# A change to a kernel

A Trainium2 kernel in Tile. Each change is traced through the code before it is run; then its result is given, and at the end why.

## The reference

~~~python
import math
import jax, jax.numpy as jnp
from jax import lax
import numpy as np
D_MODEL = 1024
BATCH = 1
SEQ = 512
DEPTH = 1
DEC_BATCH = 1
DEC_SEQ = 1024
PAST_LEN = 128
HEAD_DIM = 64
N_Q_HEADS = 8
N_KV_HEADS = 2
GROUP = N_Q_HEADS // N_KV_HEADS
ATTN_W = N_Q_HEADS * HEAD_DIM
KV_W = N_KV_HEADS * HEAD_DIM
POOL_WINDOWS = (2, 4, 8, 16)
POOL_CH = 128
POOL_W = POOL_CH * len(POOL_WINDOWS)
MIX_W = ATTN_W + POOL_W
IN_W = ATTN_W + 2 * KV_W + POOL_W
D_FF = 4 * D_MODEL
PLE_DIM = 256
GRID_W = 64
ROPE_THETA = 10000.0
ROPE_PAIRS = HEAD_DIM // 4
Q_BLOCK = 128
EPS = 1e-6
kernel_name = "hybrid_gqa_pool_encoder"
def _rmsnorm(x, g):
    xf = x.astype(jnp.float32)
    y = xf * lax.rsqrt(jnp.mean(xf * xf, axis=-1, keepdims=True) + EPS)
    return (y * g.astype(jnp.float32)).astype(x.dtype)
def _grid_angles(T):
    rows = T // GRID_W
    row = jnp.repeat(jnp.arange(rows, dtype=jnp.float32), GRID_W)
    col = jnp.tile(jnp.arange(GRID_W, dtype=jnp.float32), rows)
    inv_freq = ROPE_THETA ** (-jnp.arange(ROPE_PAIRS, dtype=jnp.float32) / ROPE_PAIRS)
    return row[:, None] * inv_freq[None, :], col[:, None] * inv_freq[None, :]
def _rope_half(x, ang):
    x1, x2 = x[..., :ROPE_PAIRS], x[..., ROPE_PAIRS:]
    c = jnp.cos(ang)[None, :, None, :]
    s = jnp.sin(ang)[None, :, None, :]
    return jnp.concatenate([x1 * c - x2 * s, x2 * c + x1 * s], axis=-1)
def _axial_rope(x, ang_row, ang_col):
    xf = x.astype(jnp.float32)
    half = HEAD_DIM // 2
    y = jnp.concatenate([_rope_half(xf[..., :half], ang_row),
                         _rope_half(xf[..., half:], ang_col)], axis=-1)
    return y.astype(x.dtype)
def _attention(q, k, v, q_g, k_g):
    B, T = q.shape[0], q.shape[1]
    ang_row, ang_col = _grid_angles(T)
    q = _axial_rope(_rmsnorm(q, q_g), ang_row, ang_col)
    k = _axial_rope(_rmsnorm(k, k_g), ang_row, ang_col)
    scale = 1.0 / math.sqrt(HEAD_DIM)
    nb = T // Q_BLOCK
    qb = q.reshape(B, nb, Q_BLOCK, N_KV_HEADS, GROUP, HEAD_DIM).transpose(1, 0, 2, 3, 4, 5)
    def block(qi):
        s = jnp.einsum('bqkgd,bskd->bkgqs', qi, k).astype(jnp.float32) * scale
        p = jax.nn.softmax(s, axis=-1).astype(v.dtype)
        return jnp.einsum('bkgqs,bskd->bqkgd', p, v)
    o = lax.map(block, qb)
    return o.transpose(1, 0, 2, 3, 4, 5).reshape(B, T, ATTN_W)
def _pool_mixer(u, w_pool, pool_scale):
    B, T, C = u.shape
    uf = u.astype(jnp.float32)
    cs = jnp.concatenate([jnp.zeros((B, 1, C), jnp.float32), jnp.cumsum(uf, axis=1)], axis=1)
    t = jnp.arange(T)
    outs = []
    for g, w in enumerate(POOL_WINDOWS):
        half = w // 2
        lo = jnp.clip(t - half, 0, T)
        hi = jnp.clip(t + half, 0, T)
        csg = cs[:, :, g * POOL_CH:(g + 1) * POOL_CH]
        win_sum = jnp.take(csg, hi, axis=1) - jnp.take(csg, lo, axis=1)
        mean = win_sum / (hi - lo).astype(jnp.float32)[None, :, None]
        outs.append(mean - uf[:, :, g * POOL_CH:(g + 1) * POOL_CH])
    d = jnp.stack(outs, axis=2).astype(u.dtype)
    y = jnp.einsum('btgc,gcd->btgd', d, w_pool).reshape(B, T, C)
    return y * pool_scale
def _layer(h, p_i, norm_mix_g, w_in, q_norm_g, k_norm_g, w_pool, pool_scale, w_out,
           norm_mlp_g, w_up, w_down, norm_ple_g, w_ple_gate, w_ple_proj):
    B, T, _ = h.shape
    a = _rmsnorm(h, norm_mix_g)
    z = a @ w_in
    q = z[..., :ATTN_W].reshape(B, T, N_Q_HEADS, HEAD_DIM)
    k = z[..., ATTN_W:ATTN_W + KV_W].reshape(B, T, N_KV_HEADS, HEAD_DIM)
    v = z[..., ATTN_W + KV_W:ATTN_W + 2 * KV_W].reshape(B, T, N_KV_HEADS, HEAD_DIM)
    u = z[..., ATTN_W + 2 * KV_W:]
    o_attn = _attention(q, k, v, q_norm_g, k_norm_g)
    o_pool = _pool_mixer(u, w_pool, pool_scale)
    h = h + jnp.concatenate([o_attn, o_pool], axis=-1) @ w_out
    m = _rmsnorm(h, norm_mlp_g)
    h = h + jnp.square(jax.nn.relu(m @ w_up)) @ w_down
    gate = jax.nn.sigmoid((_rmsnorm(h, norm_ple_g) @ w_ple_gate).astype(jnp.float32)).astype(h.dtype)
    h = h + gate * (p_i @ w_ple_proj)
    return h
def _trunk(x, p, norm_mix_g, w_in, q_norm_g, k_norm_g, w_pool, pool_scale, w_out,
           norm_mlp_g, w_up, w_down, norm_ple_g, w_ple_gate, w_ple_proj, final_norm_g):
    h = x
    for i in range(DEPTH):
        h = _layer(h, p[i], norm_mix_g[i], w_in[i], q_norm_g[i], k_norm_g[i], w_pool[i],
                   pool_scale[i], w_out[i], norm_mlp_g[i], w_up[i], w_down[i],
                   norm_ple_g[i], w_ple_gate[i], w_ple_proj[i])
    return _rmsnorm(h, final_norm_g)
def setup_inputs(seed: int = 0) -> dict:
    key = jax.random.key(seed)
    ks = jax.random.split(key, 20)
    f32 = jnp.float32
    def nrm(k, shape, scale):
        return jax.random.normal(k, shape, f32) * scale
    def gain(k, shape):
        return 1.0 + 0.05 * jax.random.normal(k, shape, f32)
    return {
        "x_prompt": nrm(ks[0], (BATCH, SEQ, D_MODEL), 1.0),
        "x_sample": nrm(ks[1], (DEC_BATCH, DEC_SEQ, D_MODEL), 1.0),
        "p_prompt": nrm(ks[2], (DEPTH, BATCH, SEQ, PLE_DIM), 1.0),
        "p_sample": nrm(ks[3], (DEPTH, DEC_BATCH, DEC_SEQ, PLE_DIM), 1.0),
        "norm_mix_g": gain(ks[4], (DEPTH, D_MODEL)),
        "w_in": nrm(ks[5], (DEPTH, D_MODEL, IN_W), D_MODEL ** -0.5),
        "q_norm_g": gain(ks[6], (DEPTH, HEAD_DIM)),
        "k_norm_g": gain(ks[7], (DEPTH, HEAD_DIM)),
        "w_pool": nrm(ks[8], (DEPTH, len(POOL_WINDOWS), POOL_CH, POOL_CH), POOL_CH ** -0.5),
        "pool_scale": gain(ks[9], (DEPTH, POOL_W)),
        "w_out": nrm(ks[10], (DEPTH, MIX_W, D_MODEL), MIX_W ** -0.5),
        "norm_mlp_g": gain(ks[11], (DEPTH, D_MODEL)),
        "w_up": nrm(ks[12], (DEPTH, D_MODEL, D_FF), D_MODEL ** -0.5),
        "w_down": nrm(ks[13], (DEPTH, D_FF, D_MODEL), D_FF ** -0.5),
        "norm_ple_g": gain(ks[14], (DEPTH, D_MODEL)),
        "w_ple_gate": nrm(ks[15], (DEPTH, D_MODEL, D_MODEL), D_MODEL ** -0.5),
        "w_ple_proj": nrm(ks[16], (DEPTH, PLE_DIM, D_MODEL), PLE_DIM ** -0.5),
        "final_norm_g": gain(ks[17], (D_MODEL,)),
    }
def reference(x_prompt, x_sample, p_prompt, p_sample, norm_mix_g, w_in, q_norm_g, k_norm_g,
              w_pool, pool_scale, w_out, norm_mlp_g, w_up, w_down, norm_ple_g, w_ple_gate,
              w_ple_proj, final_norm_g):
    y_prompt = _trunk(x_prompt, p_prompt, norm_mix_g, w_in, q_norm_g, k_norm_g, w_pool, pool_scale,
                      w_out, norm_mlp_g, w_up, w_down, norm_ple_g, w_ple_gate, w_ple_proj, final_norm_g)
    y_sample = _trunk(x_sample, p_sample, norm_mix_g, w_in, q_norm_g, k_norm_g, w_pool, pool_scale,
                      w_out, norm_mlp_g, w_up, w_down, norm_ple_g, w_ple_gate, w_ple_proj, final_norm_g)
    return (y_prompt, y_sample)
_drawn_inputs = setup_inputs
def setup_inputs(seed=0):
    import zlib
    import numpy as np
    out = dict(_drawn_inputs(seed))
    spreads = {}
    factors = {'q_norm_g': 8.0, 'k_norm_g': 8.0, 'norm_ple_g': 24.969}
    for name, (base, spread) in spreads.items():
        noise = np.random.default_rng([zlib.crc32(name.encode()), seed]).standard_normal(out[name].shape)
        drawn = base * np.exp(spread * noise) if base else spread * noise
        out[name] = __import__('jax').numpy.asarray(drawn.astype(out[name].dtype))
    for name, factor in factors.items():
        out[name] = (out[name] * factor).astype(out[name].dtype)
    return out
~~~

## The kernel

This version passes the check below. Parts that the changes do not touch are left out, as marked.

~~~python
import math
from collections import deque
from contextlib import ExitStack
import concourse.bass as bass
import concourse.tile as tile
from concourse import mybir
from concourse._compat import with_exitstack
F32 = mybir.dt.float32
F32R = mybir.dt.float32r
AF = mybir.ActivationFunctionType
ALU = mybir.AluOpType
AX = mybir.AxisListType
PSUM = bass.MemoryType.PSUM
DRAM = bass.MemoryType.DRAM
NOSYNC = mybir.DependencyInfo(mybir.DependencyClass.NoSync, mybir.DependencyReason.DATA)
P = 128
D = 1024
KD = D // P
EPS = 1e-6
NQ, NKV, HD = 8, 2, 64
NH = NQ + NKV
WINDOWS = (2, 4, 8, 16)
PAD = 8
SEQS = ((0, 8), (8, 4))
NT = 12
NF = 32
CH = 512
SLOT = 2 * (CH + 2 * PAD)
NSLOT = 49
@with_exitstack
def encoder_layer(ctx, tc, xT, xn, xr, pT, w1, w2, w_pool, w_out, w_up, w_down, w_gate, w_proj,
# ... lines 32 to 34 left out
    ve, sc, gp, sy = nc.vector, nc.scalar, nc.gpsimd, nc.sync
    class pe:
        @staticmethod
        def matmul(*a, **k):
            last_pe[0] = nc.tensor.matmul(*a, **k).ins
# ... lines 40 to 42 left out
    def load(dst, src):
        ins = sy.dma_start(dst, src).ins
        if last_pe[0] is not None:
            tc.add_manual_dep(ins, last_pe[0].name, NOSYNC, reason="not before its turn")
    def as32(ap):
        return ap.bitcast(F32)
    def flat(ap):
        return as32(ap).rearrange("p a b -> p (a b)" if len(ap.shape) == 3 else "p a b c -> p (a b c)")
    const = ctx.enter_context(tc.tile_pool(name="const", bufs=1))
    small = ctx.enter_context(tc.tile_pool(name="small", bufs=4))
    slots = ctx.enter_context(tc.tile_pool(name="slots", bufs=NSLOT))
    dram = ctx.enter_context(tc.tile_pool(name="dram", bufs=1, space=DRAM))
    pst = ctx.enter_context(tc.tile_pool(name="pst", bufs=2, space=PSUM))
    eng = mybir.EngineType
    ctx.enter_context(tc.manual_schedule(engines={eng.PE, eng.Activation, eng.DVE, eng.Pool}))
    def slot(shape, dt, name):
        n = math.prod(shape[1:])
        full = slots.tile([P, SLOT], dt, tag="s", name=name)
        v = full[:, 0:n]
        if len(shape) == 3:
            v = v.rearrange("p (a b) -> p a b", a=shape[1])
        elif len(shape) == 4:
            v = v.rearrange("p (a b c) -> p a b c", a=shape[1], b=shape[2])
        return v
    def tp_ps(name):
        return pst.tile([P, CH], F32, tag="tp", name=name)
    def psum_tags(**tags):
        pool = tc.alloc_tile_pool(name="ps_" + "_".join(tags), bufs=1, space=PSUM, reuse_waits="tile")
        def get(tag, name):
            return pool.tile([P, tags[tag][0] * CH], F32, tag=tag, name=name, bufs=tags[tag][1])
        return get, pool.release
    mhalf = const.tile([P, NH], F32, name="mhalf")
    gp.memset(mhalf, -0.5)
    def rstd_of(ss, eps, name, n=1):
        r = small.tile([P, NH], F32, tag="rstd", name=name, bufs=6)
# ... lines 78 to 80 left out
    def three(a, b):
        return ((a[0], b[0]), (a[0], b[1]), (a[1], b[0]))
    qs_d = [dram.tile([P, NQ * P], F32, name=f"qs_d{t}") for t in range(NT)]
    yT_d = [[dram.tile([P, D], F32, name=f"yT_d{c}_{g}") for g in range(4)] for c in range(3)]
    ps, ps_free = psum_tags(z=(3, 2))
    xt, W1, W2 = {}, {}, {}
    def load_x(t, parts=(slice(0, KD),)):
        raw = slot([P, KD, P], F32, f"xt{t}")
        for part in parts:
            load(raw[:, part], xT[t][:, part])
        return raw
    def split_x(t, raw, part=slice(0, KD)):
        if part.start == 0:
            xt[t] = [slot([P, KD, P], F32R, f"x{t}_{i}") for i in range(2)]
        hi, lo = (x[:, part] for x in xt[t])
        sc.copy(hi, raw[:, part])
        ve.tensor_tensor(lo, raw[:, part], as32(hi), op=ALU.subtract)
    def load_xn(t):
        nat = slot([P, D], F32, f"xn{t}")
        load(nat, xn[t * P:(t + 1) * P, :])
        return nat
    def stat_x(t, nat):
        ss = small.tile([P, 1], F32, tag="ss", name=f"ssx{t}")
        sc.activation(nat, nat, AF.Square, scale=1.0 / math.sqrt(D), accum_out=ss)
        rx[t] = rstd_of(ss, EPS, f"rx{t}")
    rx = {}
    w2raw = {}
    gmix_sb = const.tile([P, KD], F32, name="gmix_sb")
    def load_w(k):
        raw = slot([P, D], F32, f"w1r{k}")
# ... lines 111 to 133 left out
    for k in range(1, KD):
# ... lines 135 to 137 left out
        if k == 1:
            split_x(1, x1)
    n0, n1 = load_xn(0), load_xn(1)
    x2, n2 = load_x(2), load_xn(2)
    stat_x(0, n0)
    stat_x(1, n1)
    id_sb = const.tile([P, P], F32, name="id_sb")
    load(id_sb, ident)
    gple_sb = const.tile([P, KD], F32, name="gple_sb")
    load(gple_sb, g_ple)
    gmlp_sb = const.tile([P, KD], F32, name="gmlp_sb")
    load(gmlp_sb, g_mlp)
    gfin_sb = const.tile([P, KD], F32, name="gfin_sb")
    load(gfin_sb, g_fin)
    mean_sb = const.tile([P, P], F32R, name="mean_sb")
    gp.memset(as32(mean_sb), 1.0 / D)
    gp.tensor_scalar(mean_sb, as32(mean_sb), 1.0, 1.0, op0=ALU.mult, op1=ALU.mult)
    psc_sb = const.tile([P, 4], F32, name="psc_sb")
    load(psc_sb, p_scale)
    edge_sb = const.tile([P, 4, 2 * PAD], F32, name="edge_sb")
# ... lines 158 to 161 left out
    for nm, g in (("q", q_g), ("k", k_g)):
        graw = small.tile([P, HD], F32, tag="graw", name=f"g{nm}", bufs=2)
        load(graw, g)
        if nm == "k":
            gp.tensor_scalar(graw, graw, 8.0, None, op0=ALU.mult)
        tb = slot([P, 2, 8, HD], F32, f"tab{nm}")
        for i in range(2):
# ... lines 169 to 172 left out
            tab[nm, i] = tb[:, i]
    def transpose4(dst, src):
        for i in range(4):
            pe.transpose(dst[:, i * P:(i + 1) * P], src[:, i * P:(i + 1) * P], id_sb)
    zs = {}
    def mm_k(t, k):
        if k == 0:
            zs[t] = ps("z", f"z{t}")
        z = zs[t]
        for i, (x_, w_) in enumerate(((0, 0), (0, 1), (1, 0))):
            st, sp = (k == 0 and i == 0), (k == KD - 1 and i == 2)
            x = xt[t][x_][:, k, :]
            pe.matmul(z[:, 0:512], x, W1[k][w_][:, 0:512], start=st, stop=sp)
            pe.matmul(z[:, 512:1024], x, W1[k][w_][:, 512:1024], start=st, stop=sp)
            pe.matmul(z[:, 1024:1280], x, W2[k][w_], start=st, stop=sp)
    ks, vs, uT = {}, {}, {}
    def start_chunk(c):
        ks[c] = [slot([P, NKV, CH], F32R, f"ks{c}_{i}") for i in range(2)]
        vs[c] = slot([P, 4, NKV, P], F32R, f"vs{c}")
# ... lines 192 to 200 left out
    def evac(t, s):
        j = t - SEQS[s][0]
        c, b = t // 4, t % 4
        z = zs.pop(t)
        xt.pop(t)
        r = rx.pop(t)[:, 0:1]
        s1 = slot([P, D], F32, f"ea{t}")
        s2 = slot([P, D], F32, f"eb{t}")
        qz = s1[:, 0:NH * HD].rearrange("p (h d) -> p h d", h=NH)
        kd = s1[:, NH * HD:NH * HD + 256].rearrange("p (g e d) -> p g e d", g=NKV, e=2)
        un, qd = s2[:, 0:512], s2[:, 512:1024].rearrange("p (h d) -> p h d", h=NQ)
        sc.activation(un, z[:, 768:1280], AF.Copy, scale=r)
        sc.activation(s1[:, 0:NH * HD], z[:, 0:NH * HD], AF.Copy, scale=r)
        vsrc = z[:, 640:768].rearrange("p (g d) -> p g d", g=NKV)
        sc.activation(vs[c][:, b, :, 0:HD], vsrc, AF.Copy, scale=r)
        ve.scalar_tensor_tensor(vs[c][:, b, :, HD:P], vsrc, r, as32(vs[c][:, b, :, 0:HD]),
                                op0=ALU.mult, op1=ALU.subtract)
        a = slot([P, NH, HD], F32, f"ra{t}")
        ve.tensor_tensor(a, qz, qz, op=ALU.mult)
        hs = small.tile([P, NH], F32, tag="hs", name=f"hs{t}", bufs=2)
        ve.tensor_reduce(hs, a, axis=AX.X, op=ALU.add)
        hr = rstd_of(hs, HD * EPS, f"hr{t}", NH)
        ev[t] = (un, s2[:, 512:1024], s1[:, NH * HD:NH * HD + 256], (j, qz, a, qd, kd, hr))
    def rotary(t):
        j, qz, a, qd, kd, hr = ev[t][3]
        ve.tensor_tensor(qz, qz, hr.unsqueeze(2).to_broadcast([P, NH, HD]), op=ALU.mult)
        for dst, i in ((a, 0), (qz, 1)):
            ve.tensor_tensor(dst[:, 0:NQ], qz[:, 0:NQ],
                             tab["q", i][:, j, :].unsqueeze(1).to_broadcast([P, NQ, HD]), op=ALU.mult)
            ve.tensor_tensor(dst[:, NQ:NH], qz[:, NQ:NH],
                             tab["k", i][:, j, :].unsqueeze(1).to_broadcast([P, NKV, HD]), op=ALU.mult)
        ve.tensor_tensor(qd[:, :, 0:32], a[:, 0:NQ, 0:32], qz[:, 0:NQ, 32:64], op=ALU.subtract)
        ve.tensor_tensor(qd[:, :, 32:64], a[:, 0:NQ, 32:64], qz[:, 0:NQ, 0:32], op=ALU.add)
        def dup(ap):
            return ap.unsqueeze(2).to_broadcast([P, NKV, 2, 32])
        ve.tensor_tensor(kd[:, :, :, 0:32], dup(a[:, NQ:NH, 0:32]), dup(qz[:, NQ:NH, 32:64]), op=ALU.subtract)
        ve.tensor_tensor(kd[:, :, :, 32:64], dup(a[:, NQ:NH, 32:64]), dup(qz[:, NQ:NH, 0:32]), op=ALU.add)
    def turn_u(t):
        c, b = t // 4, t % 4
        if c not in uT:
            start_u(c)
        up = tp_ps(f"up{t}")
        transpose4(up, ev[t][0])
        upv = up.rearrange("p (i g t) -> p i g t", i=2, g=2)
        if t == 3:
            start_u(1)
        for i in range(2):
            sc.copy(uT[c][i][:, :, PAD + b * P:PAD + (b + 1) * P], upv[:, i])
            if t == 3:
                sc.copy(uT[1][i][:, :, 0:PAD], upv[:, i, :, P - PAD:P])
            if t == 4:
                sc.copy(uT[0][i][:, :, PAD + CH:], upv[:, i, :, 0:PAD])
    def turn_qk(t):
        c, b = t // 4, t % 4
        _, qd, kd, _ = ev.pop(t)
        qp = tp_ps(f"qp{t}")
        transpose4(qp, qd)
        kp = tp_ps(f"kp{t}")
        for i in range(NKV):
            pe.transpose(kp[:, i * P:(i + 1) * P], kd[:, i * P:(i + 1) * P], id_sb)
        qs = slot([P, 4, 2, P], F32R, f"qs{t}")
        qpv = qp.rearrange("p (i t) -> p i t", i=4)
        for e in range(2):
            h0, l0 = (0, HD) if e == 0 else (HD, 0)
            sc.copy(qs[h0:h0 + HD, :, e, :], qpv[h0:h0 + HD])
            ve.tensor_tensor(qs[l0:l0 + HD, :, e, :], qpv[h0:h0 + HD], as32(qs[h0:h0 + HD, :, e, :]),
                             op=ALU.subtract)
        sy.dma_start(qs_d[t], as32(qs).rearrange("p i e t -> p (i e t)"))
        kpv = kp[:, 0:NKV * P].rearrange("p (g t) -> p g t", g=NKV)
        kh, kl = ks[c]
        sc.copy(kh[:, :, b * P:(b + 1) * P], kpv)
        ve.tensor_tensor(kl[:, :, b * P:(b + 1) * P], kpv, as32(kh[:, :, b * P:(b + 1) * P]), op=ALU.subtract)
# ... lines 273 to 277 left out
    gp.tensor_tensor(wp[1], wpr, as32(wp[0]), op=ALU.subtract)
    def pool_window(c, g):
        w, W_ = WINDOWS[g], CH + 2 * PAD
        src = uT[c][g // 2][:, g % 2]
        ab = slot([P, 2, W_], F32, f"win{c}{g}")
        cur, oth = ab[:, 0], ab[:, 1]
        lo, hi, h = 1, W_, 1
        gp.tensor_tensor(cur[:, lo:hi], src[:, lo - 1:hi - 1], src[:, lo:hi], op=ALU.add)
        yield
        while 2 * h < w:
            lo, hi = lo + h, hi - h
            gp.tensor_tensor(oth[:, lo:hi], cur[:, lo - h:hi - h], cur[:, lo + h:hi + h], op=ALU.add)
            cur, oth, h = oth, cur, 2 * h
            yield
        for at, e, here in ((PAD, 0, c != 1), (PAD + CH - h, PAD, c != 0)):
            if here:
                gp.tensor_tensor(cur[:, at:at + h], cur[:, at:at + h], edge_sb[:, g, e:e + h], op=ALU.mult)
        dd = cur[:, PAD:PAD + CH]
        gp.tensor_scalar(dd, dd, 1.0 / w, 1.0, op0=ALU.mult, op1=ALU.mult)
        yield
        gp.tensor_tensor(dd, dd, src[:, PAD:PAD + CH], op=ALU.subtract)
        yield
        dhl = slot([P, 2, CH], F32R, f"dhl{c}{g}")
        gp.tensor_scalar(dhl[:, 0], dd, 1.0, 1.0, op0=ALU.mult, op1=ALU.mult)
        yield
        gp.tensor_tensor(dhl[:, 1], dd, as32(dhl[:, 0]), op=ALU.subtract)
        products.append((c, g, dhl))
    products, windows = [], deque()
    def pool_step():
        while windows:
            try:
                return next(windows[0])
            except StopIteration:
                windows.popleft()
                return
    def pool_product(c, g, dhl):
        py = tp_ps(f"py{c}{g}")
        for i, (w_, d_) in enumerate(three([w[:, g, :] for w in wp], [dhl[:, 0], dhl[:, 1]])):
            pe.matmul(py, w_, d_, start=i == 0, stop=i == 2)
        y = slot([P, 2, CH], F32R, f"y{c}{g}")
        sc.activation(y[:, 0], py, AF.Copy, scale=psc_sb[:, g:g + 1])
        ve.scalar_tensor_tensor(y[:, 1], py, psc_sb[:, g:g + 1], as32(y[:, 0]), op0=ALU.mult, op1=ALU.subtract)
        sy.dma_start(yT_d[c][g], flat(y))
    qsb = {}
    def load_q(t):
        qsb[t] = slot([P, NQ, P], F32R, f"qb{t}")
        load(as32(qsb[t]).rearrange("p h t -> p (h t)"), qs_d[t])
    start_chunk(0)
    mm_k(0, 0)
    for k in range(1, KD):
        mm_k(0, k)
        mm_k(1, k - 1)
    evac(0, 0)
    mm_k(1, KD - 1)
    evac(1, 0)
    split_x(2, x2)
    stat_x(2, n2)
    nxt = load_x(3), load_xn(3)
    rotary(0)
    for t in range(2, NT):
        if t % 4 == 0:
            start_chunk(t // 4)
        for k in range(KD):
            mm_k(t, k)
            if t == 2:
                if k == 0:
                    turn_u(0)
                if k == 3:
                    turn_qk(0)
            if k == 1:
                turn_u(t - 1)
            if k == 2 and t + 1 < NT:
                split_x(t + 1, nxt[0])
                stat_x(t + 1, nxt[1])
                if t + 2 < NT:
                    nxt = load_x(t + 2), load_xn(t + 2)
            if k == 3:
                rotary(t - 1)
            if k == 6:
                turn_qk(t - 1)
            if k == 2 and t in (5, 8):
                windows.extend(pool_window(t // 4 - 1, g) for g in range(4))
            if k == 4 and products:
                pool_product(*products.pop(0))
            if k > 1:
                pool_step()
            if t == NT - 1 and k == 5:
                load_q(0)
        evac(t, 0 if t < 8 else 1)
    ps_free()
    ps, ps_free = psum_tags(s=(2, 2), acc=(1, 2))
    fill = deque()
    WO = {}
    hT = {}
    def load_wo(k):
        WO[k] = slot([P, D], F32, f"wor{k}")
        load(WO[k], w_out[k * P:(k + 1) * P, :])
    def split_wo(k):
        raw, WO[k] = WO[k], [slot([P, D], F32R, f"wo{k}_{i}") for i in range(2)]
        sc.copy(WO[k][0], raw)
        gp.tensor_tensor(WO[k][1], raw, as32(WO[k][0]), op=ALU.subtract)
    class Unit:
        def __init__(self, s, t, g):
            self.s, self.t, self.g = s, t, g
            self.t0, self.n = SEQS[s]
            self.nc = self.n // 4
            self.id = f"{t}_{g}"
            self.sums = small.tile([P, 4, 2], F32, tag="sums", name=f"sums{self.id}", bufs=3)
            self.pr, self.S = {}, {}
            self.o = None
            self.pt = {}
        def score(self, j):
            hq, nch = self.g * 4 + j, self.nc
            S = ps("s", f"S{self.id}{j}")
            for c in range(nch):
                for i in range(2):
                    pe.matmul(S[:, c * CH:(c + 1) * CH], qsb[self.t][:, hq, :], ks[self.t0 // 4 + c][i][:, self.g, :],
                              start=i == 0, stop=i == 1)
            nm = small.tile([P, 1], F32, tag="nm", name=f"nm{self.id}{j}")
            ve.tensor_reduce(nm, S[:, :nch * CH], axis=AX.X, op=ALU.max, negate=True)
            self.S[j] = S, nm
        def soften(self, j):
            S, nm = self.S.pop(j)
            for c in range(self.nc):
                if j % 2 == 0:
                    self.pr[j // 2, c] = slot([P, 2, CH], F32, f"pr{self.id}{j}{c}")
                sc.activation(self.pr[j // 2, c][:, j % 2], S[:, c * CH:(c + 1) * CH], AF.Exp, bias=nm,
                              accum_out=self.sums[:, j, c:c + 1])
        def norm(self, j):
            rr = small.tile([P, 1], F32, tag="rr", name=f"rr{self.id}{j}")
# ... lines 408 to 425 left out
        def weigh(self, kt):
            if kt == 0:
                self.o = ps("acc", f"o{self.id}")
            v = vs[self.t0 // 4 + kt // 4][:, kt % 4, self.g, :]
            pt = self.pt.pop(kt)
            for i in range(2):
                pe.matmul(self.o, v, pt[:, i], start=kt == 0 and i == 0, stop=kt == self.n - 1 and i == 1)
            return kt == self.n - 1
# ... lines 434 to 443 left out
        def join(self):
# ... lines 445 to 448 left out
            sc.copy(ch, oc)
            gp.tensor_tensor(cl, oc, as32(ch), op=ALU.subtract)
            if g == NKV - 1 and b == 1:
                fill.extend(heads_out(p))
    cat, yb = {}, {}
    chores = deque()
    def wait(n):
        for _ in range(n):
            yield
    def step(n=1):
        while n and chores:
            try:
                next(chores[0])
                n -= 1
            except StopIteration:
                chores.popleft()
    def rsqrt_rows(parts, w, dst, name):
        n = w // P
        ss = tp_ps(f"ss{name}")
        for b in range(n):
            for i, part in enumerate(parts):
                pe.matmul(ss[:, b:b + 1], part[:, b * P:(b + 1) * P], as32(mean_sb[:, 0:1]),
                          start=i == 0, stop=i == len(parts) - 1)
        r = small.tile([P, 4], F32, tag="rs", name=f"rs{name}", bufs=2)
        ve.tensor_scalar(r[:, :n], ss[:, :n], EPS, None, op0=ALU.add)
        gp.tensor_tensor(r[:, :n], r[:, :n], mhalf[:, :n], op=ALU.pow)
        gp.tensor_scalar(r[:, :n], r[:, :n], float(D), None, op0=ALU.mult)
        rh = small.tile([P, 2, 4], F32R, tag="rh", name=f"rh{name}", bufs=2)
        gp.tensor_scalar(rh[:, 0, :n], r[:, :n], 1.0, 1.0, op0=ALU.mult, op1=ALU.mult)
        gp.tensor_tensor(rh[:, 1, :n], r[:, :n], as32(rh[:, 0, :n]), op=ALU.subtract)
        dg = slot([P, 2, w], F32R, f"dg{name}")
        for i, e in ((0, ve), (1, ve)):
            e.tensor_tensor(dg[:, i].rearrange("p (a b) -> p a b", a=n), id_sb.unsqueeze(1).to_broadcast([P, n, P]),
                            as32(rh[:, i, :n]).unsqueeze(2).to_broadcast([P, n, P]), op=ALU.mult)
        yield from wait(3)
        bc = tp_ps(f"bc{name}")
        for i in range(2):
            pe.matmul(bc[:, :w], mean_sb, dg[:, i], start=i == 0, stop=i == 1)
        sc.copy(dst, bc[:, :w])
        yield
    bcs = {}
    w_d = [dram.tile([P, CH], F32, name=f"w_d{c}") for c in range(3)]
    def squares(c, nm, out, e):
        acc = slot([P, 2, CH], F32, f"sq{nm}{c}")
        sc.activation(acc, hT[c][0], AF.Square)
        yield
        for a in range(1, 4):
            sq = slot([P, 2, CH], F32, f"sq{nm}{c}{a}")
            sc.activation(sq, hT[c][a], AF.Square)
            e.tensor_tensor(acc, acc, sq, op=ALU.add)
            yield
        e.tensor_tensor(acc[:, 0], acc[:, 0], acc[:, 1], op=ALU.add)
        out.append(acc)
    def prep(c):
        for a in range(4):
            for i in range(2):
                mT[c, i, a] = slot([P, 2, CH], F32R, f"m{c}_{i}_{a}")
            hi, lo = mT[c, 0, a], mT[c, 1, a]
            for e in range(2):
                g = gmlp_sb[:, 2 * a + e:2 * a + e + 1]
                sc.activation(hi[:, e], hT[c][a][:, e], AF.Copy, scale=g)
                ve.scalar_tensor_tensor(lo[:, e], hT[c][a][:, e], g, as32(hi[:, e]), op0=ALU.mult, op1=ALU.subtract)
            yield
    def mean_square(c):
        out = []
        yield from squares(c, "m", out, gp)
        acc = out[0]
        sh = slot([P, 2, CH], F32R, f"sh{c}")
        sc.copy(sh[:, 0], acc[:, 0])
        gp.tensor_tensor(sh[:, 1], acc[:, 0], as32(sh[:, 0]), op=ALU.subtract)
        yield
        yield
        bc = tp_ps(f"w{c}")
        for i in range(2):
            pe.matmul(bc, mean_sb, sh[:, i], start=i == 0, stop=i == 1)
        ve.tensor_scalar(acc[:, 0], bc, EPS, None, op0=ALU.add)
        ws[c] = acc[:, 0]
        yield
    def raise_h(c):
        for a in range(4):
            ve.tensor_tensor(hT[c][a], hT[c][a], ws[c].unsqueeze(1).to_broadcast([P, 2, CH]), op=ALU.mult)
            yield
        raised.add(c)
    def invert(c):
        for b in range(4):
            w = ws[c][:, b * P:(b + 1) * P]
            ve.reciprocal(w, w)
            yield
        sy.dma_start(w_d[c], ws[c])
        yield
    def lower_h(c, e):
        for a in range(4):
            e.tensor_tensor(hT[c][a], hT[c][a], ws[c].unsqueeze(1).to_broadcast([P, 2, CH]), op=ALU.mult)
            yield
    def stat_g(c, e):
        out = []
        yield from squares(c, "g", out, e)
        yield from wait(2)
        acc = out[0]
        yield from rsqrt_rows([acc[:, 0]], CH, acc[:, 1], f"g{c}")
        bcs[c] = acc[:, 1]
    mT, ws, raised = {}, {}, set()
    def load_pool(c):
        yb[c] = [slot([P, 2, CH], F32R, f"yb{c}{g}") for g in range(4)]
        for g in range(4):
            load(flat(yb[c][g]), yT_d[c][g])
    def load_h(c, a):
        hT.setdefault(c, {})[a] = slot([P, 2, CH], F32, f"h{c}{a}")
        load(hT[c][a], xr[c, a])
    def pool_out(c):
        st = {}
        def piece(d, q):
            def go():
                h = hT[c][d // 2][:, d % 2]
                if q == 0:
                    st[d] = ps("acc", f"pp{c}{d}")
                    if d % 2 == 0 and d < KD - 2:
                        load_h(c, d // 2 + 1)
                for g in (2 * q, 2 * q + 1):
# ... lines 568 to 572 left out
            return go
        return [piece(d, q) for d in range(KD) for q in range(2)]
    def heads_out(p):
        c, sl = p // 2, slice(p % 2 * 2 * P, (p % 2 + 1) * 2 * P)
        def piece(d):
            def go():
                h = hT[c][d // 2][:, d % 2, sl]
                po = ps("s" if p == 5 and d % 2 else "acc", f"po{p}{d}")[:, 0:2 * P]
                for k in range(4):
                    ws = [w[:, d * P:(d + 1) * P] for w in WO[k]]
                    for i, (w_, x_) in enumerate(three(ws, [x[:, k, :] for x in cat[p]])):
                        pe.matmul(po, w_, x_, start=k == 0 and i == 0, stop=k == 3 and i == 2)
                ve.tensor_tensor(h, po, h, op=ALU.add)
                if d == KD - 1 and p % 2 and c < 2:
                    chores.append(mean_square(c))
                if d == KD - 1 and p == 5:
                    chores.extend((prep(2), mean_square(2), raise_h(2), invert(0), invert(1), invert(2)))
            return go
        return [piece(d) for d in range(KD)]
    WM, rr_ = {}, {}
    def mt(c, i, k):
        return mT[c, i, k // 2][:, k % 2, :]
    def load_mlp(f):
        W = []
        for nm, src in (("u", w_up[f]), ("d", w_down[f * P:(f + 1) * P, :])):
            raw = slot([P, D], F32, f"w{nm}r{f}")
            load(raw, src)
            W.append(raw)
        WM[f] = W
    units = [(s, t, g) for s in range(2) for t in range(SEQS[s][0], sum(SEQS[s])) for g in range(NKV)]
    kv_d = [dram.tile([P, D], F32, name=f"kv_d{i}") for i in range(3)]
    def store_kv():
        for d_, x in zip(kv_d, (*ks.pop(2), vs.pop(2))):
            sy.dma_start(d_, flat(x))
    def load_k():
# ... lines 608 to 613 left out
    def product():
        pool_product(*products.pop(0))
    first_prompt = 4 * NKV * SEQS[0][1]
    extras = {1: (lambda: turn_u(NT - 1),), 3: (lambda: rotary(NT - 1),), 8: (lambda: turn_qk(NT - 1), store_kv),
              first_prompt - 2: (load_k,), first_prompt: (load_v,)}
    for k in range(4, 8):
        load_wo(k)
    load_pool(0)
    load_h(0, 0)
    def also(*acts):
        return lambda: [act() for act in acts]
    wo_in = [also(lambda: [load_wo(k) for k in range(4)])] + [lambda k=k: split_wo(k) for k in range(4)]
    wo_back = [also(lambda: [load_wo(k) for k in range(4, 8)], lambda: load_pool(2), lambda: load_h(2, 0))]
    wo_back += [lambda k=k: split_wo(k) for k in range(4, 8)]
    pool1 = pool_out(1)
    pool0 = pool_out(0)
    pool0[12] = also(pool0[12], lambda: load_pool(1), lambda: load_h(1, 0))
    fill.extend(pool0 + pool1 + wo_in)
    windows.extend(pool_window(2, g) for g in range(4))
    CHORES = {95: prep(0)}
    WO_BACK, WO_SPLIT = 71, {0: 4, 1: 5, 2: 6, 3: 7}
    turning, lag, last, done = [], [], None, []
    for at in range(4 * len(units) + 6):
        idx, j = divmod(at, 4)
        if j == 0:
            cur = Unit(*units[idx]) if idx < len(units) else None
            if cur and cur.g == 0 and cur.t + 1 < NT:
                load_q(cur.t + 1)
        if at in CHORES:
            chores.append(CHORES[at])
        if at == 97:
            load_mlp(0)
        if at == WO_BACK:
            fill.extend(wo_back)
            fill.extend(pool_out(2))
        for un_ in done:
            un_.finish()
        joining = done
        if last:
            last[0].soften(last[1])
        fresh = turning.pop(0) if turning else []
        if cur:
            cur.score(j)
        if last:
            last[0].norm(last[1])
            if last[1] == 3:
                n = last[0].n
                turning += [[(last[0], kt) for kt in range(i * n // 4, (i + 1) * n // 4)] for i in range(4)]
        filled = bool(fill) and at >= 4
        if filled:
            done = [un_ for un_, kt in lag if un_.weigh(kt)]
        for un_, kt in fresh:
            un_.turn(kt)
        for un_, kt in fresh:
            un_.split(kt)
        for un_ in joining:
            un_.join()
        if not filled:
            done = [un_ for un_, kt in lag if un_.weigh(kt)]
        if at >= 4:
            for _ in range(1 if cur else 2):
                if fill:
                    fill.popleft()()
        lag = fresh
        last = (cur, j) if cur else None
        for go in extras.get(at, ()):
            go()
        if at in WO_SPLIT:
            split_wo(WO_SPLIT[at])
        if at > 3:
            if products:
                pool_product(*products.pop(0))
            pool_step()
            step()
    for un_ in done:
        un_.finish()
        un_.join()
    def split_mlp(f):
        for i, nm in enumerate("ud"):
            raw = WM[f][i]
            hl = [slot([P, D], F32R, f"w{nm}{i}_{f}") for i in range(2)]
            sc.copy(hl[0], raw)
            gp.tensor_tensor(hl[1], raw, as32(hl[0]), op=ALU.subtract)
            WM[f][i] = hl
    def up(f, c, hooked=False):
# ... lines 699 to 705 left out
        a = small.tile([P, CH], F32, tag="ra", name=f"ra{f}{c}", bufs=1)
# ... lines 707 to 709 left out
        gp.tensor_tensor(a, a, a, op=ALU.mult)
        rr_[f, c] = r
        low.append(lambda: ve.tensor_tensor(r[:, 1], a, as32(r[:, 0]), op=ALU.subtract))
    def down_part(f, c, a, pd, first, last):
        r = rr_[f, c]
        for e in range(2):
# ... lines 716 to 728 left out
    def down2(f, c, ahead=1):
        pds = {}
        for a in range(ahead):
            pds[a] = ps("d", f"pd{f}{c}{a}")
            down_part(f, c, a, pds[a], True, False)
        while low:
            low.popleft()()
        for a in range(4):
            if a not in pds:
                pds[a] = ps("d", f"pd{f}{c}{a}")
                down_part(f, c, a, pds[a], True, False)
            step()
            down_part(f + 1, c, a, pds[a], False, True)
            down_add(c, a, pds[a])
            step()
    low = deque()
    split_mlp(0)
    load_mlp(1)
    chores.extend((prep(1), raise_h(0), raise_h(1)))
    while fill:
        fill.popleft()()
        if len(fill) < 8:
            step()
    ps_free()
    ps, ps_free = psum_tags(d=(2, 3))
    split_mlp(1)
    WG, WP, gin = {}, {}, {}
# ... lines 756 to 758 left out
    def split_g(k):
        raw, WG[k] = WG[k], [slot([P, D], F32R, f"wg{k}_{i}") for i in range(2)]
        g = gple_sb[:, k:k + 1]
        sc.activation(WG[k][0], raw, AF.Copy, scale=g)
        ve.scalar_tensor_tensor(WG[k][1], raw, g, as32(WG[k][0]), op0=ALU.mult, op1=ALU.subtract)
# ... lines 764 to 767 left out
        raw, WP[k] = WP[k], [slot([P, D], F32R, f"wpj{k}_{i}") for i in range(2)]
        sc.copy(WP[k][0], raw)
        gp.tensor_tensor(WP[k][1], raw, as32(WP[k][0]), op=ALU.subtract)
# ... lines 771 to 793 left out
    LF = NF - 1
# ... lines 795 to 845 left out
    ps, ps_free = psum_tags(g=(1, 6))
    def gate(c, o, w, d, sq):
        cols, tok = slice(d * P, (d + 1) * P), slice(o, o + w)
        a, e = divmod(d, 2)
        pj = ps("g", f"pj{c}{o}{d}")[:, :w]
        for k in range(2):
            ws = [x[:, cols] for x in WP[k]]
            for i, (w_, x_) in enumerate(three(ws, [x[:, k, tok] for x in gin[c, "p"]])):
                pe.matmul(pj, w_, x_, start=k == 0 and i == 0, stop=k == 1 and i == 2)
        step()
        pg = ps("g", f"pg{c}{o}{d}")[:, :w]
        for k in range(KD):
            ws = [x[:, cols] for x in WG[k]]
            for i, (w_, x_) in enumerate(three(ws, [x[:, k % 2, tok] for x in gin[c, "h"][k // 2]])):
                pe.matmul(pg, w_, x_, start=k == 0 and i == 0, stop=k == KD - 1 and i == 2)
            if k == 3:
                step()
        if d == 0:
            while c not in bcs:
                step()
        if d == KD - 1 and c < 2 and o == 0:
            for _ in gate_in(c + 1, ve):
                pass
        s = slot([P, w], F32, f"s{c}{o}{d}")
        h = hT[c][a][:, e, tok]
        ve.tensor_tensor(s, pg, bcs[c][:, tok], op=ALU.mult)
        sc.activation(s, s, AF.Sigmoid)
        ve.tensor_tensor(s, pj, s, op=ALU.mult)
        ve.tensor_tensor(h, h, s, op=ALU.add)
        sc.activation(s, h, AF.Square)
        if d == 0:
            sq.append(s)
        elif d < KD - 1 or o == 0:
            gp.tensor_tensor(sq[0], sq[0], s, op=ALU.add)
        else:
            sq.append(s)
    def finish(c, o, w, sq):
        tok = slice(o, o + w)
        if c < 2 or o == 0:
            yield from wait(3)
        r = slot([P, w], F32, f"fr{c}{o}")
        yield from rsqrt_rows(sq, w, r, f"f{c}{o}")
        for a in range(4):
            for e in range(2):
                h = hT[c][a][:, e, tok]
                ve.scalar_tensor_tensor(h, h, gfin_sb[:, 2 * a + e:2 * a + e + 1], r, op0=ALU.mult, op1=ALU.mult)
            sy.dma_start(y_out[c, a][:, :, tok], hT[c][a][:, :, tok])
            yield
    groups = ((0, 0, CH), (1, 0, CH), (2, 0, CH // 2), (2, CH // 2, CH // 2))
    for c, o, w in groups:
        sq = []
        for d in range(KD):
            if d == 6 and c < 2:
                load_pp(c + 1)
            gate(c, o, w, d, sq)
        if c == 0:
            chores.extend((lower_w(2), lower_h(2, ve), stat_g(2, ve)))
        chores.append(finish(c, o, w, sq))
    while chores:
        step()
    ps_free()
_OUTS = [((3, 4, P, 2, CH), "float32")]
# ... lines 908 to 921 left out
    def rows(g):
        return np.broadcast_to(g, (P, g.shape[-1]))
# ... lines 924 to 950 left out
def kernel(**inputs):
# ... lines 952 to 958 left out
    for name, a in _layout(inputs).items():
        a = _np.ascontiguousarray(a)
        arrays[f"in_{name}_dram"] = a
        args.append(nc.dram_tensor(f"in_{name}_dram", a.shape, _mybir.dt.from_np(a.dtype), kind="ExternalInput").ap())
    for i, (shape, dtype) in enumerate(_OUTS):
        dt = _mybir.dt.from_np(_np.dtype(dtype))
        args.append(nc.dram_tensor(f"out_{i}_dram", shape, dt, kind="ExternalOutput").ap())
# ... lines 966 to 970 left out
~~~

## The check

Each version is built for the chip and then run in the instruction-level simulator with its race detector on. The run must end, and the outputs must be finite and agree with the reference within bounds. A version can fail by a data race, a semaphore race, a deadlock, NaN or inf, wrong values, a read of memory that it has not written, or a refusal by the build. The simulator fills memory that was never written with NaN and refuses most reads of bytes that still belong to an earlier tile. Tile gives a tile its slot at its first write; tiles of one tag take their slots in the order in which the code first writes them, while other ready work may be reordered; a deadlock over slots is found when the kernel is built. The race detector takes semaphore waits and drains, with what follows from them, as order. Queue order serves between TensorE's matmuls and transposes, except in the row-tile case below; on another engine it does not order a compute instruction's write after an earlier compute instruction's read, whatever the distance. It also counts as data races, when nothing orders them, two engines on one PSUM bank and 32-partition quadrant, reads included; two matmuls from different row tiles of one tiling mode into one bank and quadrant; and two Pool instructions in which different Q7 cores both read or both write the same 16 partitions, the cores being counted from each operand's start partition. A wait on an engine's compute instruction covers its earlier compute instructions. Most reads of SBUF or PSUM bytes last written under another tensor's name are refused, padding included.

## Change 1, to the kernel above

~~~diff
--- before.py
+++ after.py
@@ -149,9 +149,9 @@
     load(gmlp_sb, g_mlp)
     gfin_sb = const.tile([P, KD], F32, name="gfin_sb")
     load(gfin_sb, g_fin)
-    mean_sb = const.tile([P, P], F32R, name="mean_sb")
-    gp.memset(as32(mean_sb), 1.0 / D)
-    gp.tensor_scalar(mean_sb, as32(mean_sb), 1.0, 1.0, op0=ALU.mult, op1=ALU.mult)
+    ones_sb = const.tile([P, P], F32R, name="ones_sb")
+    gp.memset(as32(ones_sb), 1.0)
+    gp.tensor_scalar(ones_sb, as32(ones_sb), 1.0, 1.0, op0=ALU.mult, op1=ALU.mult)
     psc_sb = const.tile([P, 4], F32, name="psc_sb")
     load(psc_sb, p_scale)
     edge_sb = const.tile([P, 4, 2 * PAD], F32, name="edge_sb")
@@ -322,60 +322,16 @@
     def load_q(t):
         qsb[t] = slot([P, NQ, P], F32R, f"qb{t}")
         load(as32(qsb[t]).rearrange("p h t -> p (h t)"), qs_d[t])
-    start_chunk(0)
-    mm_k(0, 0)
-    for k in range(1, KD):
-        mm_k(0, k)
-        mm_k(1, k - 1)
-    evac(0, 0)
-    mm_k(1, KD - 1)
-    evac(1, 0)
-    split_x(2, x2)
-    stat_x(2, n2)
-    nxt = load_x(3), load_xn(3)
-    rotary(0)
-    for t in range(2, NT):
-        if t % 4 == 0:
-            start_chunk(t // 4)
-        for k in range(KD):
-            mm_k(t, k)
-            if t == 2:
-                if k == 0:
-                    turn_u(0)
-                if k == 3:
-                    turn_qk(0)
-            if k == 1:
-                turn_u(t - 1)
-            if k == 2 and t + 1 < NT:
-                split_x(t + 1, nxt[0])
-                stat_x(t + 1, nxt[1])
-                if t + 2 < NT:
-                    nxt = load_x(t + 2), load_xn(t + 2)
-            if k == 3:
-                rotary(t - 1)
-            if k == 6:
-                turn_qk(t - 1)
-            if k == 2 and t in (5, 8):
-                windows.extend(pool_window(t // 4 - 1, g) for g in range(4))
-            if k == 4 and products:
-                pool_product(*products.pop(0))
-            if k > 1:
-                pool_step()
-            if t == NT - 1 and k == 5:
-                load_q(0)
-        evac(t, 0 if t < 8 else 1)
-    ps_free()
-    ps, ps_free = psum_tags(s=(2, 2), acc=(1, 2))
     fill = deque()
     WO = {}
     hT = {}
     def load_wo(k):
         WO[k] = slot([P, D], F32, f"wor{k}")
         load(WO[k], w_out[k * P:(k + 1) * P, :])
-    def split_wo(k):
+    def split_wo(k, e=ve):
         raw, WO[k] = WO[k], [slot([P, D], F32R, f"wo{k}_{i}") for i in range(2)]
         sc.copy(WO[k][0], raw)
-        gp.tensor_tensor(WO[k][1], raw, as32(WO[k][0]), op=ALU.subtract)
+        e.tensor_tensor(WO[k][1], raw, as32(WO[k][0]), op=ALU.subtract)
     class Unit:
         def __init__(self, s, t, g):
             self.s, self.t, self.g = s, t, g
@@ -386,9 +342,9 @@
             self.pr, self.S = {}, {}
             self.o = None
             self.pt = {}
-        def score(self, j):
+        def score(self, j, tag="s"):
             hq, nch = self.g * 4 + j, self.nc
-            S = ps("s", f"S{self.id}{j}")
+            S = ps(tag, f"S{self.id}{j}")
             for c in range(nch):
                 for i in range(2):
                     pe.matmul(S[:, c * CH:(c + 1) * CH], qsb[self.t][:, hq, :], ks[self.t0 // 4 + c][i][:, self.g, :],
@@ -462,30 +418,35 @@
                 n -= 1
             except StopIteration:
                 chores.popleft()
-    def rsqrt_rows(parts, w, dst, name):
+    def rsqrt_rows(parts, w, name):
         n = w // P
         ss = tp_ps(f"ss{name}")
         for b in range(n):
             for i, part in enumerate(parts):
-                pe.matmul(ss[:, b:b + 1], part[:, b * P:(b + 1) * P], as32(mean_sb[:, 0:1]),
+                pe.matmul(ss[:, b:b + 1], part[:, b * P:(b + 1) * P], as32(ones_sb[:, 0:1]),
                           start=i == 0, stop=i == len(parts) - 1)
         r = small.tile([P, 4], F32, tag="rs", name=f"rs{name}", bufs=2)
-        ve.tensor_scalar(r[:, :n], ss[:, :n], EPS, None, op0=ALU.add)
+        ve.tensor_scalar(r[:, :n], ss[:, :n], 1.0 / D, EPS, op0=ALU.mult, op1=ALU.add)
         gp.tensor_tensor(r[:, :n], r[:, :n], mhalf[:, :n], op=ALU.pow)
-        gp.tensor_scalar(r[:, :n], r[:, :n], float(D), None, op0=ALU.mult)
+        spread = [P, n, P]
+        bc = tp_ps(f"bc{name}")
+        if len(parts) > 1:
+            dg = slot([P, w], F32, f"dg{name}")
+            ve.tensor_tensor(dg.rearrange("p (a b) -> p a b", a=n), id_sb.unsqueeze(1).to_broadcast(spread),
+                             r[:, :n].unsqueeze(2).to_broadcast(spread), op=ALU.mult)
+            pe.matmul(bc[:, :w], as32(ones_sb), dg, start=True, stop=True)
+            return bc[:, :w]
         rh = small.tile([P, 2, 4], F32R, tag="rh", name=f"rh{name}", bufs=2)
         gp.tensor_scalar(rh[:, 0, :n], r[:, :n], 1.0, 1.0, op0=ALU.mult, op1=ALU.mult)
         gp.tensor_tensor(rh[:, 1, :n], r[:, :n], as32(rh[:, 0, :n]), op=ALU.subtract)
         dg = slot([P, 2, w], F32R, f"dg{name}")
-        for i, e in ((0, ve), (1, ve)):
-            e.tensor_tensor(dg[:, i].rearrange("p (a b) -> p a b", a=n), id_sb.unsqueeze(1).to_broadcast([P, n, P]),
-                            as32(rh[:, i, :n]).unsqueeze(2).to_broadcast([P, n, P]), op=ALU.mult)
+        for i in range(2):
+            ve.tensor_tensor(dg[:, i].rearrange("p (a b) -> p a b", a=n), id_sb.unsqueeze(1).to_broadcast(spread),
+                             as32(rh[:, i, :n]).unsqueeze(2).to_broadcast(spread), op=ALU.mult)
         yield from wait(3)
-        bc = tp_ps(f"bc{name}")
         for i in range(2):
-            pe.matmul(bc[:, :w], mean_sb, dg[:, i], start=i == 0, stop=i == 1)
-        sc.copy(dst, bc[:, :w])
-        yield
+            pe.matmul(bc[:, :w], ones_sb, dg[:, i], start=i == 0, stop=i == 1)
+        return bc[:, :w]
     bcs = {}
     w_d = [dram.tile([P, CH], F32, name=f"w_d{c}") for c in range(3)]
     def squares(c, nm, out, e):
@@ -516,12 +477,11 @@
         sh = slot([P, 2, CH], F32R, f"sh{c}")
         sc.copy(sh[:, 0], acc[:, 0])
         gp.tensor_tensor(sh[:, 1], acc[:, 0], as32(sh[:, 0]), op=ALU.subtract)
-        yield
-        yield
+        yield from wait(3)
         bc = tp_ps(f"w{c}")
         for i in range(2):
-            pe.matmul(bc, mean_sb, sh[:, i], start=i == 0, stop=i == 1)
-        ve.tensor_scalar(acc[:, 0], bc, EPS, None, op0=ALU.add)
+            pe.matmul(bc, ones_sb, sh[:, i], start=i == 0, stop=i == 1)
+        ve.tensor_scalar(acc[:, 0], bc, 1.0 / D, EPS, op0=ALU.mult, op1=ALU.add)
         ws[c] = acc[:, 0]
         yield
     def raise_h(c):
@@ -545,8 +505,10 @@
         yield from squares(c, "g", out, e)
         yield from wait(2)
         acc = out[0]
-        yield from rsqrt_rows([acc[:, 0]], CH, acc[:, 1], f"g{c}")
+        bc = yield from rsqrt_rows([acc[:, 0]], CH, f"g{c}")
+        sc.copy(acc[:, 1], bc)
         bcs[c] = acc[:, 1]
+        yield
     mT, ws, raised = {}, {}, set()
     def load_pool(c):
         yb[c] = [slot([P, 2, CH], F32R, f"yb{c}{g}") for g in range(4)]
@@ -586,7 +548,7 @@
                 if d == KD - 1 and p % 2 and c < 2:
                     chores.append(mean_square(c))
                 if d == KD - 1 and p == 5:
-                    chores.extend((prep(2), mean_square(2), raise_h(2), invert(0), invert(1), invert(2)))
+                    chores.extend((prep(2), mean_square(2), raise_h(1), raise_h(2), invert(0), invert(1), invert(2)))
             return go
         return [piece(d) for d in range(KD)]
     WM, rr_ = {}, {}
@@ -599,6 +561,59 @@
             load(raw, src)
             W.append(raw)
         WM[f] = W
+    unit = Unit(0, 0, 0)
+    first = {1: (lambda: unit.score(0, "z"),), 2: (lambda: load_wo(4),), 3: (lambda: load_wo(5),),
+             4: (lambda: unit.soften(0), lambda: load_wo(6)),
+             5: (lambda: unit.norm(0), lambda: load_wo(7)),
+             6: (lambda: unit.score(1, "z"), lambda: split_wo(4), lambda: load_h(0, 0)),
+             7: (lambda: load_pool(0), lambda: split_wo(5))}
+    start_chunk(0)
+    mm_k(0, 0)
+    for k in range(1, KD):
+        mm_k(0, k)
+        mm_k(1, k - 1)
+    evac(0, 0)
+    mm_k(1, KD - 1)
+    evac(1, 0)
+    split_x(2, x2)
+    stat_x(2, n2)
+    nxt = load_x(3), load_xn(3)
+    rotary(0)
+    for t in range(2, NT):
+        if t % 4 == 0:
+            start_chunk(t // 4)
+        for k in range(KD):
+            mm_k(t, k)
+            if t == 2:
+                if k == 0:
+                    turn_u(0)
+                if k == 3:
+                    turn_qk(0)
+            if k == 1:
+                turn_u(t - 1)
+            if k == 2 and t + 1 < NT:
+                split_x(t + 1, nxt[0])
+                stat_x(t + 1, nxt[1])
+                if t + 2 < NT:
+                    nxt = load_x(t + 2), load_xn(t + 2)
+            if k == 3:
+                rotary(t - 1)
+            if k == 6:
+                turn_qk(t - 1)
+            if k == 2 and t in (5, 8):
+                windows.extend(pool_window(t // 4 - 1, g) for g in range(4))
+            if k == 4 and products:
+                pool_product(*products.pop(0))
+            if k > 1:
+                pool_step()
+            if (t, k) == (NT - 2, 6):
+                load_q(0)
+            if t == NT - 1:
+                for go in first.get(k, ()):
+                    go()
+        evac(t, 0 if t < 8 else 1)
+    ps_free()
+    ps, ps_free = psum_tags(s=(2, 2), acc=(1, 2))
     units = [(s, t, g) for s in range(2) for t in range(SEQS[s][0], sum(SEQS[s])) for g in range(NKV)]
     kv_d = [dram.tile([P, D], F32, name=f"kv_d{i}") for i in range(3)]
     def store_kv():
@@ -614,12 +629,8 @@
     def product():
         pool_product(*products.pop(0))
     first_prompt = 4 * NKV * SEQS[0][1]
-    extras = {1: (lambda: turn_u(NT - 1),), 3: (lambda: rotary(NT - 1),), 8: (lambda: turn_qk(NT - 1), store_kv),
+    extras = {3: (lambda: turn_u(NT - 1),), 5: (lambda: rotary(NT - 1),), 10: (lambda: turn_qk(NT - 1), store_kv),
               first_prompt - 2: (load_k,), first_prompt: (load_v,)}
-    for k in range(4, 8):
-        load_wo(k)
-    load_pool(0)
-    load_h(0, 0)
     def also(*acts):
         return lambda: [act() for act in acts]
     wo_in = [also(lambda: [load_wo(k) for k in range(4)])] + [lambda k=k: split_wo(k) for k in range(4)]
@@ -631,9 +642,11 @@
     fill.extend(pool0 + pool1 + wo_in)
     windows.extend(pool_window(2, g) for g in range(4))
     CHORES = {95: prep(0)}
-    WO_BACK, WO_SPLIT = 71, {0: 4, 1: 5, 2: 6, 3: 7}
-    turning, lag, last, done = [], [], None, []
-    for at in range(4 * len(units) + 6):
+    WO_BACK, WO_SPLIT = 71, {2: 6, 3: 7}
+    turning, lag, done = [], [], []
+    cur, last = unit, (unit, 1)
+    load_q(1)
+    for at in range(2, 4 * len(units) + 6):
         idx, j = divmod(at, 4)
         if j == 0:
             cur = Unit(*units[idx]) if idx < len(units) else None
@@ -659,7 +672,7 @@
             if last[1] == 3:
                 n = last[0].n
                 turning += [[(last[0], kt) for kt in range(i * n // 4, (i + 1) * n // 4)] for i in range(4)]
-        filled = bool(fill) and at >= 4
+        filled = bool(fill) and at >= 3
         if filled:
             done = [un_ for un_, kt in lag if un_.weigh(kt)]
         for un_, kt in fresh:
@@ -670,8 +683,8 @@
             un_.join()
         if not filled:
             done = [un_ for un_, kt in lag if un_.weigh(kt)]
-        if at >= 4:
-            for _ in range(1 if cur else 2):
+        if at >= 3:
+            for _ in range(2 if 3 < at < 9 or not cur else 1):
                 if fill:
                     fill.popleft()()
         lag = fresh
@@ -744,7 +757,7 @@
     low = deque()
     split_mlp(0)
     load_mlp(1)
-    chores.extend((prep(1), raise_h(0), raise_h(1)))
+    chores.extend((prep(1), raise_h(0)))
     while fill:
         fill.popleft()()
         if len(fill) < 8:
@@ -858,7 +871,7 @@
             ws = [x[:, cols] for x in WG[k]]
             for i, (w_, x_) in enumerate(three(ws, [x[:, k % 2, tok] for x in gin[c, "h"][k // 2]])):
                 pe.matmul(pg, w_, x_, start=k == 0 and i == 0, stop=k == KD - 1 and i == 2)
-            if k == 3:
+            if k in ((3,), (2, 5), (3,))[c]:
                 step()
         if d == 0:
             while c not in bcs:
@@ -879,16 +892,24 @@
             gp.tensor_tensor(sq[0], sq[0], s, op=ALU.add)
         else:
             sq.append(s)
+            for a in (2, 3):
+                h = hT[c][a][:, 1, tok]
+                sc.activation(h, h, AF.Copy, scale=gfin_sb[:, 2 * a + 1:2 * a + 2])
     def finish(c, o, w, sq):
-        tok = slice(o, o + w)
-        if c < 2 or o == 0:
+        tok, final = slice(o, o + w), c == 2 and o > 0
+        gains = [gfin_sb[:, d:d + 1] for d in range(KD)]
+        if not final:
             yield from wait(3)
+        bc = yield from rsqrt_rows(sq, w, f"f{c}{o}")
         r = slot([P, w], F32, f"fr{c}{o}")
-        yield from rsqrt_rows(sq, w, r, f"f{c}{o}")
+        sc.copy(r, bc)
         for a in range(4):
             for e in range(2):
                 h = hT[c][a][:, e, tok]
-                ve.scalar_tensor_tensor(h, h, gfin_sb[:, 2 * a + e:2 * a + e + 1], r, op0=ALU.mult, op1=ALU.mult)
+                if final and a > 1 and e:
+                    gp.tensor_tensor(h, h, r, op=ALU.mult)
+                else:
+                    ve.scalar_tensor_tensor(h, h, gains[2 * a + e], bc if final else r, op0=ALU.mult, op1=ALU.mult)
             sy.dma_start(y_out[c, a][:, :, tok], hT[c][a][:, :, tok])
             yield
     groups = ((0, 0, CH), (1, 0, CH), (2, 0, CH // 2), (2, CH // 2, CH // 2))
~~~

### Trace

1. Hunks in order.
 - `mean_sb` (1/D) becomes `ones_sb` (1.0), in const.
 - The projection loop moves below `load_mlp`. `split_wo` gains `e=ve`, and `score` gains `tag`.
 - `rsqrt_rows` returns its PSUM tile `bc` (tag tp), with a single fp32 matmul when `len(parts) > 1`.
 - `mean_square` scales by 1/D and waits three steps; `stat_g` copies `bc` itself.
 - `raise_h(1)` moves into the p == 5 chores.
 - `first` runs `unit.score(0, "z")`, `soften`, `norm`, `load_wo` 4 to 7, `split_wo` 4 and 5, `load_h(0, 0)` and `load_pool(0)` inside t = 11. `load_q(0)` moves to (10, 6).
 - `extras` become 3, 5, 10. The unit loop starts at 2. `fill` starts at 3 and pops two pieces for 3 < at < 9.
 - `gate` and `finish` change their step count, pre-scale two h rows, and use Pool for two products.

2. Constants. Before, the sum was multiplied by 1/D in the matmul and `r` by D afterwards. Now `ss` is a plain sum, `ve.tensor_scalar(..., 1.0 / D, EPS, op0=ALU.mult, op1=ALU.add)` makes the mean plus EPS, and ones times the diagonal of r gives r in every row. `mean_square` gets the same form. The values agree.

3. New z tiles. The pool has `z=(3, 2)`. z10 and z11 occupy both slots at t = 11, k = 0. `unit.score(0, "z")` at k = 1 takes z10's slot once `evac(10)`, already issued, is done. S0 covers 2 x 512 of its 1536 columns. `soften(0)` and its max reduction are S0's readers, issued by k = 4; `score(1, "z")` at k = 6 then reuses that slot, since z11 is still live. No cycle: each reader precedes the next writer in program order.

4. Is S1 read after its pool is released? `ps_free()` follows `evac(11)`, while `last[0].soften(1)` runs at at = 2, before `score(2)` writes tag "s". The read precedes the new write in the code. Whether the release sees a later accessor, with `reuse_waits="tile"`, is not decided by printed lines. This stays a possibility, not a finding.

5. SBUF slots at t = 11. `mm_k(11, k)` is the last reader of `W1[k]`, so two slots of the 49 come free per k. New first writes: one at k = 2, one at k = 3, three at k = 4 (two `pr` and one `wor`), one at k = 5, three at k = 6, six at k = 7. That is 15 in all, against 16 freed by `W1`. Cumulatively at k = 4 it is 5 against 10, and at k = 6 it is 9 against 14. No shortage is shown.

6. Output weights for the fill. At at = 3 the first piece runs. `split_wo` 4 and 5 ran in t = 11; `WO_SPLIT` splits 6 at at = 2 and 7 at the end of at = 3. Piece 1 runs at at = 4, so all four are split by then. Which `WO` a piece reads lies in left-out lines; with `g in (2 * q, 2 * q + 1)` the order fits.

7. When does `load_pool(1)` run now? `fill` begins with `pool0`, which has 8 x 2 = 16 pieces, and `pool0[12] = also(pool0[12], lambda: load_pool(1), ...)`. Pops: at = 3 takes piece 0; at = 4 takes 1 and 2; 5 takes 3 and 4; 6 takes 5 and 6; 7 takes 7 and 8; 8 takes 9 and 10; 9 takes 11; 10 takes 12. So `load_pool(1)` runs at at = 10. Before the change it was one piece per `at` from 4, so piece 12 ran at at = 16.

8. Who writes what `load_pool(1)` reads? `load(flat(yb[c][g]), yT_d[c][g])` reads `yT_d[1][0..3]`, written only by `sy.dma_start(yT_d[c][g], flat(y))` in `pool_product`. A window yields after the first add, after each doubling, after the scale, after the subtraction and after `dhl[:, 0]`, and one further call ends it. That is 5, 6, 7 and 8 calls for windows 2, 4, 8 and 16, so 26 per chunk.

9. Calls in the projection loop. `pool_step()` runs for k = 2 to 7, six per t, with work from t = 5. Chunk 0's 26 calls are 24 through t = 8, plus k = 2 and k = 3 of t = 9. Chunk 1, although queued at t = 8, starts at t = 9, k = 4: 4 calls at t = 9, 6 at t = 10, 6 at t = 11, so 16. Windows g = 0 and g = 1 use 11; g = 2 has had 5 of its 7. Ten calls remain.

10. Calls in the unit loop. `if at > 3:` is unchanged: first one product, then one `pool_step()`. The ten calls fall at at = 4 to 13. Window g = 2 ends at at = 5 and its product runs at at = 6. Window g = 3 takes its eight calls at at = 6 to 13, appends to `products` at 13, and `pool_product(1, 3, ...)` runs at at = 14. In the passing code this preceded the load at 16; the numbers agree with a working order.

11. Does anything speed up the pool work to match? `first` holds no `pool_step`, and `extras` at 3, 5 and 10 hold only `turn_u`, `rotary`, `turn_qk` and `store_kv`. `product` has no printed caller before this point. So at at = 10 `load_pool(1)` issues a DMA from `yT_d[1][3]`, whose only write is issued four iterations later, at at = 14. No earlier write exists for a dependency to attach to. The load reads DRAM that was never written. Its result feeds `pool_out(1)`.

12. Remaining places. `load_pool(0)` at (11, 7) reads chunk 0, whose last product ran at t = 9, k = 4: sound. `turn_u(11)` at at = 3 precedes chunk 2's first window call at at = 14. `raise_h(1)` now follows `prep(1)` and still precedes `invert(1)`; readers of `raised` are left out.

13. The final group. Only c = 2, o = 256 has two parts. The gains for d = 5 and d = 7 are applied after the Squares of h, and `finish` skips them on the Pool path, whose operands `h` and `r` are in SBUF. VectorE reads `bc` as its only PSUM tensor, which the Trainium skill's PSUM page allows (at most one per instruction). The values are right.

14. Weighing. The early `load_pool(1)` is certain from the trace order on every schedule; the S1 lifetime of step 4 is only possible. The forecast is a read of the unwritten `yT_d[1][3]`, caught as such whether at build or in the simulator; NaN further on would be its consequence.

Verdict before the run: it reads memory that it has not written, or goes out of bounds (chance of passing: 4 in 100).

### Result

The version produced NaN or inf.

~~~text
NonfiniteError: yT_d1_3_92 has 131072 nan elements, 100%
~~~

## Trying a fix

Step 11 already found this fault. The message's yT_d1_3_92 is yT_d[1][3], and its 131072 NaN elements are the whole tile, 128 x 1024: load_pool(1) reads it at at = 10, before the product due at at = 14 stores it.

~~~diff
--- before.py
+++ after.py
@@ -697,5 +697,6 @@
             if products:
                 pool_product(*products.pop(0))
-            pool_step()
+            for _ in range(2 if at < 9 else 1):
+                pool_step()
             step()
     for un_ in done:
~~~

The ten remaining chunk 1 calls now fall in pairs at at = 4 to 8. Product g = 2 runs at at = 5 and g = 3 at at = 9, before the load at at = 10. Chunk 2 windows start at at = 9, after turn_u(11) at at = 3. Window slots are still held one after another, and uT[1] is freed sooner. The main risk is a second fault hidden by the NaN, such as the early S1 tile's lifetime or a PSUM race. Chance of passing: 77 in 100.

The patched version passed the check.

The run confirms the order: with the ten calls paired at `at` = 4 to 8, chunk 1's last product precedes its load; the patched version was not run on a chip. The patch cures the fault and keeps both the faster `fill` pops and the early load. It gives up the even spacing of Pool window work over those iterations. More `pool_step()` calls in the projection loop are another place to mend.

## Why change 1 failed

The deciding rule is how Tile tracks dependencies, in the order in which the code issues accesses: a read orders only behind writes already traced. The check's NaN fill exposes it. In the kernel before the change, one pop per iteration from 4 put the load at 16, behind the last product. A chip would be harmed: the load would fetch whatever bytes the DRAM tile held before, since the store whose completion it needs has not been issued.

The trace in hindsight. The forecast was right about the cause: steps 7 to 11 decided it, and their counts hold.

Step 14 errs in "caught as such": the check reported the NaN that fills the DRAM tile, and not a read of unwritten memory.

Step 5's "two slots of the 49 come free per k" rests on left-out lines, and step 6 on a left-out piece body; step 12 leaves `raised`'s readers open.

Step 4's possible S1 lifetime fault stands in the patched version too: its release and `soften(1)` lines are unchanged there, so the passing check settles that doubt for the simulator. The slot doubt of the failing version closes by its own run: it was built and simulated, and a deadlock over slots is found at the build.

To carry over. When a change makes one work queue drain faster, recount where each load hung on that queue now falls against the separately paced queue that traces the write it reads.
